# A change to a kernel

A Trainium2 kernel in Tile. Each change is traced through the code before it is run; then its result is given, and at the end why.

## The inputs

From the reference program:

~~~python
D_MODEL = 1024
BATCH = 1
SEQ = 128
DEPTH = 2
DEC_BATCH = 1
DEC_SEQ = 1024
PAST_LEN = 128
GRID_W = 64
RWKV_HEAD = 64
N_RWKV = 4
D_RWKV = N_RWKV * RWKV_HEAD
LORA_W = 64
LORA_A = 64
GN_EPS = 64e-5
MLA_HEADS = 8
MLA_NOPE = 64
MLA_ROPE = 32
MLA_V = 64
D_MLA = MLA_HEADS * MLA_V
Q_RANK = 256
KV_RANK = 128
ROPE_BASE = 10000.0
ROPE_PAIRS_AXIS = MLA_ROPE // 4
SOFTMAX_SCALE = (MLA_NOPE + MLA_ROPE) ** -0.5
Q_BLOCK = 128
LRU_BLOCKS = 4
LRU_BLOCK = 64
D_LRU = LRU_BLOCKS * LRU_BLOCK
CONV_W = 4
CONV_LEFT = 2
LRU_C = 8.0
IN_SIZES = (D_RWKV, D_RWKV, D_RWKV, D_RWKV, Q_RANK, KV_RANK, MLA_ROPE, D_MLA, D_LRU, D_LRU)
D_IN = sum(IN_SIZES)
D_MIX = D_RWKV + D_MLA + D_LRU
ALPHA = (2 * DEPTH) ** 0.25
OUT_INIT = (8 * DEPTH) ** -0.25
LN_EPS = 1e-5
kernel_name = "hybrid_rwkv7_mla_rglru_diffusion_step"
~~~

The reference program's inputs, by name, type and shape:

~~~text
x_prompt: float32 [1, 128, 1024]
x_sample: float32 [1, 1024, 1024]
state_rwkv: float32 [1, 2, 2, 4, 64, 64]
cache_mla_ckv: float32 [1, 2, 128, 128]
cache_mla_krope: float32 [1, 2, 128, 32]
state_lru: float32 [1, 2, 2, 256]
c: float32 [1, 1024]
c_ctx: float32 [1024]
w_mod: float32 [2, 1024, 3072]
b_mod: float32 [2, 3072]
w_in: float32 [2, 1024, 2464]
rw_w0: float32 [2, 2, 256]
rw_w1: float32 [2, 2, 1024, 64]
rw_w2: float32 [2, 2, 64, 256]
rw_a0: float32 [2, 2, 256]
rw_a1: float32 [2, 2, 1024, 64]
rw_a2: float32 [2, 2, 64, 256]
rw_kk: float32 [2, 256]
rw_ka: float32 [2, 256]
rw_rk: float32 [2, 4, 64]
rw_lnx_g: float32 [2, 256]
rw_lnx_b: float32 [2, 256]
mla_qnorm: float32 [2, 256]
mla_wuq: float32 [2, 256, 768]
mla_kvnorm: float32 [2, 128]
mla_wukv: float32 [2, 128, 1024]
lru_conv_w: float32 [2, 4, 256]
lru_conv_b: float32 [2, 256]
lru_wa: float32 [2, 2, 4, 64, 64]
lru_ba: float32 [2, 2, 256]
lru_wx: float32 [2, 2, 4, 64, 64]
lru_bx: float32 [2, 2, 256]
lru_lambda: float32 [2, 2, 256]
w_out: float32 [2, 1024, 1024]
ln_g: float32 [2, 1024]
ln_b: float32 [2, 1024]
~~~

## The kernel

This version passes the check below. Parts that the changes do not touch are left out, as marked.

~~~python
import math
from contextlib import ExitStack
import numpy as np
import concourse.bass as bass
import concourse.tile as tile
from concourse import bass_utils, mybir
from concourse._compat import with_exitstack
F32 = mybir.dt.float32
F32R = mybir.dt.float32r
AF = mybir.ActivationFunctionType
ALU = mybir.AluOpType
AX = mybir.AxisListType
ADD, SUB, MUL, POW, MAX = ALU.add, ALU.subtract, ALU.mult, ALU.pow, ALU.max
L = 2
D = 1024
NS = 1024
NP = 128
NT = NS + NP
NTILE = NT // 128
KT = D // 128
# ... lines 21 to 23 left out
H = 8
# ... lines 25 to 28 left out
SM_SCALE = 96 ** -0.5
LWS = -0.5 * math.exp(-0.5)
NKS = 128 + NS
CQ_AT = 4
ORDER = (2,3,8,0,1,4,5,6,7)
PROMPT_AT = ((0, 0), (9, 4))
XW = 1154
V_BM, V_W0, V_A0, V_KK, V_KA, V_RK, V_QN, V_KVN = 0, 24, 28, 32, 34, 36, 38, 40
# ... lines 37 to 42 stand in the diff
                  wukv_in, lruw_in, wout_in, st_in, ckvc_in, krc_in,
                  x_out, st_out, ckv_out, kr_out, lru_out, dbg=None, layers=L):
    nc = tc.nc
    dbg = dbg or {}
    PS = bass.MemoryType.PSUM
    cp = ctx.enter_context(tc.tile_pool(name="cp", bufs=1))
# ... lines 49 to 56 stand in the diff
        return sb.tile(shape, dt, name=f"{tag}_{uid[0]}", tag=tag, bufs=bufs or BUFS[tag])
    def shaped(v, shape):
        names = "abcdefg"[:len(shape) - 1]
        if len(names) == 1:
            return v
        return v.rearrange(f"p ({' '.join(names)}) -> p {' '.join(names)}", **dict(zip(names[:-1], shape[1:-1])))
    def W(tag, shape, dt=F32):
        n = int(np.prod(shape[1:]))
        return shaped(T(tag, [128, WORDS.get(tag, 512)], dt)[: shape[0], :n], shape)
    def cut(t, at, shape):
        return shaped(t[: shape[0], at:at + int(np.prod(shape[1:]))], shape)
    PB = {"a": 2, "b": 2, "pv": 1, "cx": 1, "rw": 2}
    def P(tag="a"):
        uid[0] += 1
        return pp.tile([128, 512], F32, name=f"ps_{tag}_{uid[0]}", tag=tag, bufs=PB[tag])
    dma = nc.sync.dma_start
    mm = nc.tensor.matmul
    act = nc.scalar.activation
    vtt, vts, vstt = nc.vector.tensor_tensor, nc.vector.tensor_scalar, nc.vector.scalar_tensor_tensor
    gtt = nc.gpsimd.tensor_tensor
    def tap(name, ap, idx=None):
        if name in dbg:
            dma(dbg[name] if idx is None else dbg[name][idx], ap)
# ... lines 80 to 92 left out
    two = cp.tile([128, 64], F32, name="two")
    nc.vector.memset(two, 2.0)
    def rsqrt(out, in_, n, eps, tag="sm"):
        t = T(tag, [128, 16])
        nc.vector.tensor_scalar(t[:, :n], in_, float(eps), None, op0=ADD)
        gtt(out, t[:, :n], nhalf.to_broadcast([128, n]), op=POW)
# ... lines 99 to 102 left out
    ct = T("sm", [128, 16])
    act(ct, cT.rearrange("p a b -> p (a b)"), AF.Tanh, scale=0.5)
    vstt(ct, ct, 1.0, cT.rearrange("p a b -> p (a b)"), ADD, MUL)
    nc.vector.tensor_scalar(cS[:, :, 0:2], ct.rearrange("p (a b) -> p b a", a=2), 0.5, None, op0=MUL)
    def dram(shape, name, bufs=1):
        uid[0] += 1
        return dr.tile(shape, F32, name=f"{name}_{uid[0]}", tag=name, bufs=bufs)
    x1_d = dram([NT, D], "x1_d")
    def mm3(ps, pairs):
        n = len(pairs)
        for i_, (ah, al, bh, bl) in enumerate(pairs):
            mm(ps, lhsT=ah, rhs=bh, start=i_ == 0, stop=False)
            mm(ps, lhsT=ah, rhs=bl, start=False, stop=False)
            mm(ps, lhsT=al, rhs=bh, start=False, stop=i_ == n - 1)
    def load_split(dst_h, dst_l, src):
        n = src.shape[2]
        for o in range(0, n, 128):
            m = min(128, n - o)
            for k in range(0, KT, 4):
                raw = W("kp", [128, 4, m])
                dma(raw, src[:, k:k + 4, o:o + m])
                nc.scalar.copy(dst_h[:, k:k + 4, o:o + m], raw)
                vtt(dst_l[:, k:k + 4, o:o + m], raw, dst_h[:, k:k + 4, o:o + m], op=SUB)
    def adaln_begin(l):
        vec = sb.tile([128, NV], F32, name=f"vec{l}", tag="vec", bufs=2)
        dma(vec, vec_in[l])
        modT = sb.tile([128, 16, 2], F32, name=f"modT{l}", tag="modT", bufs=2)
        return vec, modT, dram([2, D], "grow_d", 2)
    def adaln(l, ada, n0, n1, tag, half_=None, pt=None):
        vec, modT, gate_row = ada
        cw = 256 if tag == "t" else 128
        kw = KT if tag == "t" else 4
        for n in range(n0, n1):
            for o in range(0, 256, cw) if half_ is None else [128 * half_]:
                wm = [W(tag, [128, kw, cw]) for _ in range(KT // kw)]
                for i, w in enumerate(wm):
                    dma(w, wmod_in[l, n, :, kw * i:kw * i + kw, o:o + cw])
                ps = P(pt or "a")
# ... lines 141 to 147 stand in the diff
                if n < 8:
                    m0 = 2 * n + o // 128
                    for j in range(nj):
                        mm(pm[:, 2 * j:2 * j + 2], lhsT=row[:, 128 * j:128 * j + 128], rhs=sel, start=True, stop=True)
                    vtt(modT[:, m0:m0 + nj, :], pm[:, 0:2 * nj].rearrange("p (j s) -> p j s", s=2),
# ... lines 153 to 159 stand in the diff
            nc.vector.tensor_scalar(modT[:, 8:16, :], modT[:, 8:16, :], 1.0, None, op0=ADD)
    def first_weights(l):
        wh, wl = W("t", [128, KT, 288], F32R), W("t", [128, KT, 288], F32R)
        load_split(wh, wl, wtk_in[l, :, :, 0:288])
        return wh, wl
    ada = adaln_begin(0)
    adaln(0, ada, 0, 8, "t")
    w1 = first_weights(0)
    for l in range(layers):
# ... lines 169 to 172 left out
        hv = sb.tile([128, 24], F32, name=f"hv{l}", tag="hv", bufs=2)
# ... lines 174 to 178 left out
        nc.vector.tensor_scalar(omk, kah, -1.0, 1.0, op0=MUL, op1=ADD)
        sp = sb.tile([128, 24], F32, name=f"sp{l}", tag="sp", bufs=2)
        lam = vec[:, V_LAM:V_LAM + 4]
        y_, z_, z2, p_, m4sp = (sp[:, 4 * i:4 * i + 4] for i in range(5))
        nc.vector.tensor_scalar(p_, lam, -1.0, None, op0=MUL)
        vtt(y_, lam, p_, op=ALU.min)
        act(y_, y_, AF.Exp)
        nc.vector.tensor_scalar(z_, y_, 2.0, None, op0=ADD)
        nc.vector.reciprocal(z_, z_)
        vtt(z_, z_, y_, op=MUL)
        vtt(z2, z_, z_, op=MUL)
        nc.vector.memset(m4sp, 1.0 / 17.0)
        for n_ in (15, 13, 11, 9, 7, 5, 3, 1):
            vtt(m4sp, m4sp, z2, op=MUL)
            nc.vector.tensor_scalar(m4sp, m4sp, 1.0 / n_, None, op0=ADD)
        vtt(m4sp, m4sp, z_, op=MUL)
        nc.vector.tensor_scalar(p_, p_, 0.0, -4.0, op0=MAX, op1=MUL)
        vstt(m4sp, m4sp, -8.0, p_, MUL, ADD)
        Ub = {}
        xs_ = {}
        def load_x(i):
            xs_[i] = [W("rw2", [128, 512]) for _ in range(2)]
            for j in range(2):
                dma(xs_[i][j], (x_in if l == 0 else x1_d)[128 * i:128 * i + 128, 512 * j:512 * j + 512])
        def make_u(i):
            b, bt = divmod(i, 3)
            if b not in Ub:
                Ub[b] = W("t", [128, KT, BLK], F32R), W("t", [128, KT, BLK], F32R)
            s = 0 if i < NS // 128 else 1
            st = T("sm", [128, 16])
            xh = xs_[i]
            for j in range(2):
                nc.vector.bn_stats(st[:, 6 * j:6 * j + 6], xh[j])
            mv = T("sm", [128, 16])
            nc.vector.bn_aggr(mv[:, 0:2], st[:, 0:12].rearrange("p (a b) -> p a b", a=2))
            rsqrt(mv[:, 2:3], mv[:, 1:2], 1, LN_EPS)
            cs = slice(128 * bt, 128 * bt + 128)
# ... lines 216 to 246 left out
        def u_tile(i):
            h_, l_ = Ub[i // 3]
            cs = slice(128 * (i % 3), 128 * (i % 3) + 128)
# ... lines 250 to 254 left out
        for n_, i in enumerate(ORDER):
# ... lines 256 to 318 left out
        for i in range(NTILE):
# ... lines 320 to 340 left out
            for j in range(2):
                h_, l_ = (t_[:, 128 * bt:128 * bt + 128] for t_ in cqs[b % 2][j])
# ... lines 343 to 365 left out
        def lru_piece(f, p):
# ... lines 367 to 371 left out
            st = lru[f]
# ... lines 373 to 375 left out
            for e in range(2):
# ... lines 377 to 381 left out
                tr, a_, q_ = W("rw2", [128, n]), W("rw2", [128, n]), W("rw2", [128, n])
# ... lines 383 to 413 left out
        ada_todo = [(l, ada, n, h_) for n in range(8, 12) for h_ in range(2)] if l == 0 else []
# ... lines 415 to 422 left out
        for n_, t in enumerate(order):
# ... lines 424 to 429 left out
            for j in range(NBLK):
                ps = P("a")
                bs = slice(BLK * j, BLK * j + BLK)
                cs = slice(6 * j, 6 * j + 6)
# ... lines 434 to 466 left out
            if t == FT_R + 1:
# ... lines 468 to 472 left out
                inv = T("smr", [128, 36])
# ... lines 474 to 481 left out
                for f in range(2):
                    for jj in range(NBLK):
                        ib = W("rw2", [128, 3, 128])
                        for eo in range(2):
                            src = inv_d[3 * jj:3 * jj + 3, f, eo, :]
# ... lines 487 to 494 left out
            ada_todo = ada_todo[1:] if n_ >= 0 else ada_todo
# ... lines 496 to 511 left out
        kt = [shaped(t_[:, 0:2 * NKS].bitcast(F32R), [128, 2, NKS]) for t_ in ktT]
        def val(i):
            return V0[:, i, :] if i < 6 else V1[:, 512 * (i - 6):512 * (i - 5)] if i < 9 else Vp
        for i in range(10):
            ps = P("a")
            ks = slice(128 * i, 128 * i + 128)
            mm3(ps, [(ckvh[:, ks], ckvl[:, ks], wv[0], wv[1])])
            nc.scalar.copy(val(i), ps)
        ktp = [t_[:, 2 * NKS:2 * NKS + 512].bitcast(F32R) for t_ in ktT]
# ... lines 521 to 523 left out
        for n_, (k_, n) in enumerate(ktz):
# ... lines 525 to 529 left out
        for o, n, src in ((0, 128, krc_in[l]), (128, 512, krT_d[:, 128:640]), (640, 512, krT_d[:, 640:1152]), (NKS, 128, krT_d[:, NKS:NKS + 128])):
            raw = W("pe", [128, 512])
            dma(raw[64:96, :n], src)
            for b in range(2):
                if o < NKS:
                    dh, dl, rr = kt[b][64:96, 0, o:o + n], kt[b][64:96, 1, o:o + n], raw[64:96, :n]
                else:
                    dh, dl = (k_[64:96, 256 * b:256 * b + 256].rearrange("p (h t) -> p h t", h=2) for k_ in ktp)
                    rr = raw[64:96, None, :n].to_broadcast([32, 2, n])
                nc.scalar.copy(dh, rr)
                vtt(dl, rr, dh, op=SUB)
        w2 = sb.tile([128, 2, 256], F32, name=f"w2_{l}", tag="w2", bufs=1)
        dma(w2, w2_in[l])
        lnx = sb.tile([128, 2, 2, 64], F32, name=f"lnx{l}", tag="lnx", bufs=1)
        for eo in range(2):
# ... lines 545 to 547 left out
        sets = [T("t", [128, 3072]) for _ in range(3)]
        s3, s4, s5 = (T("t", [128, 3072]) for _ in range(3))
        wsets = []
        for i in range(3):
            wsets.append(dict(
                ezr=cut(sets[i], 0, [128, 2, 2, 2, 2, 2, 64]),
                bkt=cut(sets[i], 2048, [128, 2, 2, 2, 2, 64]),
                abr=cut(s3, 1024 * i, [128, 2, 2, 2, 64]),
                tt=cut(s3, 1024 * i + 512, [128, 2, 2, 2, 64])))
# ... lines 557 to 559 left out
        svs = [cut(s5, 256 + 512 * i, [128, 2, 2, 2, 64]) for i in range(2)]
        U8 = [128, 2, 4, 64]
        Of, Bd, BdT, HT = cut(s5, 1280, U8), cut(V1, 1536, U8), cut(V1, 2048, U8), cut(V1, 2560, U8)
# ... lines 563 to 567 left out
        fl3 = lambda t: t.rearrange("p a b c -> p (a b c)")
        flat = lambda t: t.rearrange("p a b -> p (a b)")
        def prep_window(w, fc, bc):
            w.update(fc=fc, bc=bc)
            ezr, bkt, abr = w["ezr"], w["bkt"], w["abr"]
            abz = w["abz"] = W("abz", [128, 2, 2, 2, 64])
# ... lines 574 to 577 left out
            S8 = [128, 2, 2, 2, 64]
            tw, ta = W("rw2", S8), W("rw2", S8)
            for d in range(2):
                pl = P("rw")
                plv = pl.rearrange("p (a s f t) -> p a s f t", a=2, s=2, f=2)
                rows = slice(64 * d, 64 * d + 64)
# ... lines 584 to 592 stand in the diff
            f8 = lambda t: t.rearrange("p d s f t -> p (d s f) t")
            lw_, Lc = tw, W("rw2", S8)
            nc.vector.tensor_scalar(fl(lw_), fl(tw), LWS, LWS, op0=MUL, op1=ADD)
            nc.vector.tensor_tensor_scan(f2(Lc)[:, 0], rst, f2(lw_)[:, 0], 0.0, op0=MUL, op1=ADD)
            nc.vector.tensor_tensor_scan(f2(Lc)[:, 1, ::-1], rst, f2(lw_)[:, 1, ::-1], 0.0, op0=MUL, op1=ADD)
            eLx, eL, eLm = W("rw2", S8), lw_, Lc
            gtt(fl(eLx), fl(Lc), fl(lw_), op=SUB)
            act(fl(eLx), fl(eLx), AF.Exp)
            act(fl(eL), fl(Lc), AF.Exp)
            act(fl(eLm), fl(Lc), AF.Exp, scale=-1.0)
            wc = w["wc"] = T("wc", [128, 2, 2, 2], bufs=4)
# ... lines 604 to 606 left out
            kx = W("rw2", S8)
            for f in range(2):
                act(f4(kx)[:, :, f, :], f4(ta)[:, :, f, :], AF.Identity, scale=kah[:, f:f + 1], bias=omk[:, f:f + 1])
            vtt(f4(kx), f4(kx), k4, op=MUL)
            t1 = ta
            vstt(t1.rearrange("p d s f t -> p (d s) (f t)"), t1.rearrange("p d s f t -> p (d s) (f t)"), 1.0,
                 nkk4.rearrange("p a f t -> p a (f t)"), ADD, MUL)
            bk8 = bk.rearrange("p d s f o t -> p (d s f) o t")
            vstt(bk8[:, :, 1, :], f8(t1), -0.5, f8(eLm), MUL, MUL)
            for eo in range(2):
                R_ = slice(64 * eo, 64 * eo + 64)
                ez = ezr[R_, eo].rearrange("p d s f z t -> p (d s) f z t")
                vtt(ez[:, :, :, 0, :], nkk4[R_], f4(eLx)[R_], op=MUL)
                gtt(ez[:, :, :, 1, :], r4[R_], f4(eL)[R_], op=MUL)
                vtt(bk8[R_, :, 2 - 2 * eo, :], f8(kx)[R_], f8(eLm)[R_], op=MUL)
            bkf = bk.rearrange("p d s f o t -> p d s f (o t)")
            for s in range(2):
                for eo in range(2):
                    pa = P("rw")
                    R_ = slice(64 * eo, 64 * eo + 64)
                    K_ = slice(64 * (1 - eo), 64 * (1 - eo) + 64)
                    o = 64 * (1 - eo)
                    pav = pa.rearrange("p (d f c) -> p d f c", d=2, f=2)
                    for d in range(2):
# ... lines 631 to 636 stand in the diff
                    nc.scalar.copy(abz[R_, :, s], pav[R_, :, :, 0:64])
                    nc.scalar.copy(abr[R_, :, s], pav[R_, :, :, 64:128])
            for d in range(2):
                v_ = abr[:, d].rearrange("p s f t -> p (s f) t")
                gtt(v_, v_, mask[:, d, None, 64:128].to_broadcast([128, 4, 64]), op=MUL)
            for eo in range(2):
                pb = P("rw")
                pbv = pb.rearrange("p (d s f k) -> p d s f k", d=2, s=2, f=2)
                R_ = slice(64 * eo, 64 * eo + 64)
                o = 64 * (1 - eo)
                for d in range(2):
# ... lines 648 to 653 stand in the diff
            for d in range(2):
                for eo in range(2):
                    R_ = slice(64 * eo, 64 * eo + 64)
                    dst = N_d[d, 0, eo, 0:64, :]
                    dma(bass.AP(tensor=dst.tensor, offset=dst.offset, ap=[[64, 64], [2 * 4160, 4], [1, 64]]),
                        abz[R_, d].rearrange("p s f t -> p (s f) t"))
                    gtt(Of[R_, d].rearrange("p a (b c) -> p a b c", b=4), abz[R_, d].rearrange("p s f (b c) -> p (s f) b c", b=4),
                        omask[R_, d, None, :, None].to_broadcast([64, 4, 4, 16]), op=MUL)
            for d in range(2):
                src = N_d[d, 0, 0, 0:1, 0:1]
                dma(U_[96 * d:96 * d + 32], bass.AP(tensor=src.tensor, offset=src.offset, ap=[[1040, 32], [64, 16], [1, 16]]))
# ... lines 665 to 667 left out
            for t in range(15, 0, -1):
# ... lines 669 to 671 left out
                vtt(X[0:64, 0:t, t:16], X[0:64, 0:t, t:16], tv, op=ADD)
            nc.scalar.copy(XO[0:32], X[0:32])
            nc.vector.tensor_copy(flat(XO)[32:64], flat(X)[32:64, ::-1])
            nc.scalar.copy(XO[64:96], X[0:32].rearrange("p a b -> p b a"))
            nc.vector.tensor_copy(XO[96:128], X[32:64, ::-1, ::-1].rearrange("p a b -> p b a"))
            X_d = dram([2, 2, 4, 2, 64, 16], "X_d", 2)
            dma(X_d.rearrange("o d a e i j -> (o d a e i j)").rearrange("(p x) -> p x", p=128), flat(XO))
            for o in (1, 0):
                for eo in range(2):
                    dma(Bdc[64 * eo:64 * eo + 64, o], X_d[o, :, :, eo].rearrange("d a i j -> i (d a) j"))
# ... lines 682 to 687 stand in the diff
                for d in range(2):
                    for a in range(4):
                        for eo in range(2):
# ... lines 691 to 701 stand in the diff
            for d, c in ((0, w["fc"][s]), (1, w["bc"][s])):
                for eo in range(2):
                    dma(sv[half_(1 - eo), eo, d], v_d[64 * c:64 * c + 64, eo])
        def set_state(st, ST):
            sv = st[2]
            nc.scalar.copy(sv[0:64, 0], ST[0:64])
            nc.scalar.copy(sv[64:128, 1], ST[64:128])
# ... lines 709 to 715 stand in the diff
            v4 = lambda t: t.rearrange("p (d f v) -> p d f v", d=2, f=2)
            pR, pY = v4(pX[:, 0:256]), v4(pX[:, 256:512])
            if s:
                pR, pY = pY, pR
            pS, pN = pR, pY
# ... lines 721 to 755 stand in the diff
            dma(y, yr_d[0, c0:c0 + n].rearrange("c p f -> p c f"))
            dma(y1, yr_d[1, c0:c0 + n].rearrange("c p f -> p c f"))
            vtt(y, y, y1, op=ADD)
            st = T("gst", [128, 8, 6], bufs=1)
            mv = T("gmv", [128, 8, 2], bufs=1)
            rs = T("smr", [128, 16])
            yv = y.rearrange("p c (f v) -> p (c f) v", f=2)
            for i_ in range(g):
                nc.vector.bn_stats(st[:, i_], yv[:, i_])
            for i_ in range(g):
                nc.vector.bn_aggr(mv[:, i_], st[:, i_:i_ + 1])
            rsqrt(rs[:, 0:g], mv[:, 0:g, 1], g, GN_EPS, "smr")
            for i_ in range(g):
                vts(yv[:, i_], yv[:, i_], mv[:, i_, 0:1], rs[:, i_:i_ + 1], op0=SUB, op1=MUL)
            y4 = y.rearrange("p c (f v) -> p c f v", f=2)
            vtt(y4, y4, lnx[:, 0, None].to_broadcast([128, n, 2, 64]), op=MUL)
            gtt(y4, y4, lnx[:, 1, None].to_broadcast([128, n, 2, 64]), op=ADD)
            vt = W("rw2", [128, n, 128])
            for eo in range(2):
                dma(vt[64 * eo:64 * eo + 64], v_d[64 * c0:64 * (c0 + n), eo].rearrange("(c t) f v -> t c (f v)", t=64))
# ... lines 776 to 786 stand in the diff
                    R_ = slice(64 * eo, 64 * eo + 64)
                    vtt(gt[R_], ptv[0:64, 0:n, eo], gt[R_], op=MUL)
                dma(yT_d[c0 // 2:(c0 + n) // 2, :, f, :].rearrange("i p t -> p i t"),
                    gt.rearrange("p c t -> p (c t)").rearrange("p (i t) -> p i t", t=128))
        wins = [((16, 17), (17, 16))] + [((2 * i, 2 * i + 1), (15 - 2 * i, 14 - 2 * i)) for i in range(8)]
        STp = new_state()
# ... lines 793 to 830 stand in the diff
            b = h % 2
            hs = slice(64 * h, 64 * h + 64)
# ... lines 833 to 838 stand in the diff
        def prompt_keys(g):
            ps = P("a")
# ... lines 841 to 846 stand in the diff
        for pair in qs_:
            for t_ in pair:
                nc.gpsimd.memset(t_[96:128].bitcast(F32), 0.0)
        def prep_unit(u):
            h, q0 = u["h"], u["q0"]
            qh, qo = qs_[u["i"] % 3]
            ql = qo[0:96].bitcast(F32)
            for d_, r0, n in ((qn_d, 0, 64), (qr_d, 64, 32)):
                if q0 < NS:
                    dma(ql[r0:r0 + n], d_[n * h:n * h + n, q0:q0 + 512])
                else:
                    dma(ql[r0:r0 + n].rearrange("p (h t) -> p h t", h=4), d_[n * h:n * (h + 4), q0:].rearrange("(h p) t -> p h t", h=4))
            nc.scalar.copy(qh[0:96], ql)
            gtt(qo[0:96], ql, qh[0:96], op=SUB)
            mx = T("sm", [128, 16])
            m1 = T("sm", [128, 16])
            if q0 < NS:
                for qt in range(4):
                    qc = qh[0:96, 128 * qt:128 * qt + 128]
# ... lines 866 to 871 stand in the diff
                    nc.vector.tensor_copy(mx[:, qt:qt + 1], sc[:, 511:512])
                ps = P("b")
# ... lines 874 to 879 stand in the diff
                ps = P("b")
# ... lines 881 to 935 stand in the diff
                for e in range(2):
# ... lines 937 to 943 stand in the diff
                    i0 = (q0 + 256 * e) // 128
                    dma(yT_d[i0:i0 + 2, r0:r0 + 64, 2 + h // 2, :].rearrange("i p t -> p i t"),
                        gm[64 * e:64 * e + 64].rearrange("p (i t) -> p i t", t=128))
            else:
                dma(yT_d[NTILE - 1, :, 2 + h // 2:4 + h // 2, :], gm.rearrange("p (f t) -> p f t", f=2))
        us = [dict(h=h, q0=q0) for h in range(H) for q0 in (0, 512)]
        for at, h in PROMPT_AT:
# ... lines 951 to 975 stand in the diff
                    tt_ = W("pe", [128, 4, 128])
                    dma(tt_, yT_d[i, :, 4 * j:4 * j + 4])
                    dma(dbg["yT"][l, i, :, 4 * j:4 * j + 4], tt_)
        wo_h = [W("t", [128, 3, D], F32R) for _ in range(3)]
        wo_l = [W("t", [128, 3, D], F32R) for _ in range(3)]
        for k in range(KT):
            for j in range(2):
                raw = W("kp", [128, 512])
                js = slice(512 * j, 512 * j + 512)
                dma(raw, wout_in[l, 128 * k:128 * k + 128, js])
                nc.scalar.copy(wo_h[k // 3][:, k % 3, js], raw)
# ... lines 987 to 992 left out
        for s in range(2):
            dma(gb[:, s], gate_row[s:s + 1].to_broadcast([128, D]))
            gtt(gb[:, s], gb[:, s], lgb[:, 2], op=ADD)
        if l + 1 < layers:
            w1 = first_weights(l + 1)
        for i in ORDER:
            s = 0 if i < NS // 128 else 1
            yh, yl = [], []
            for j in range(2):
                yr = W("pe", [128, 4, 128])
                dma(yr, yT_d[i, :, 4 * j:4 * j + 4])
                h_, l_ = W("q", [128, 4, 128], F32R), W("kp", [128, 4, 128], F32R)
                nc.scalar.copy(h_, yr)
                gtt(l_, yr, h_, op=SUB)
                yh.append(h_)
                yl.append(l_)
            st = T("sm", [128, 16])
            zt = []
            for j in range(2):
                js = slice(512 * j, 512 * j + 512)
                xt = W("rw2", [128, 512])
                dma(xt, (x_in if l == 0 else x1_d)[128 * i:128 * i + 128, js])
                ps = P("a")
                mm3(ps, [(yh[k // 4][:, k % 4], yl[k // 4][:, k % 4], wo_h[k // 3][:, k % 3, js], wo_l[k // 3][:, k % 3, js]) for k in range(KT)])
                z = W("rw2", [128, 512])
                vtt(z, ps, gb[:, s, js], op=MUL)
                vstt(z, xt, ALPHA, z, MUL, ADD)
                nc.vector.bn_stats(st[:, 6 * j:6 * j + 6], z)
                zt.append(z)
            mv = T("sm", [128, 16])
            nc.vector.bn_aggr(mv[:, 0:2], st[:, 0:12].rearrange("p (a b) -> p a b", a=2))
            rsqrt(mv[:, 2:3], mv[:, 1:2], 1, LN_EPS)
            for j in range(2):
                js = slice(512 * j, 512 * j + 512)
# ... lines 1027 to 1031 left out
def _consts():
# ... lines 1033 to 1046 left out
    inv = (np.float32(10000.0) ** (-np.arange(8, dtype=np.float32) / np.float32(8))).astype(np.float32)
    row = np.repeat(np.arange(NS // 64), 64).astype(np.float32)
# ... lines 1049 to 1059 left out
def _layout(x_prompt, x_sample, state_rwkv, cache_mla_ckv, cache_mla_krope, state_lru, c, c_ctx,
# ... lines 1061 to 1063 left out
    A = np.asarray
    C = np.ascontiguousarray
# ... lines 1066 to 1075 left out
    kp = lambda w: w.reshape(w.shape[:-2] + (KT, 128, w.shape[-1])).swapaxes(-3, -2)
# ... lines 1077 to 1097 left out
    st = A(state_rwkv)[0].reshape(L, 2, 2, 2, 64, 64)
    st = C(st.transpose(0, 3, 5, 1, 2, 4).reshape(L, 128, 2, 2, 64))
# ... lines 1100 to 1110 left out
_OUTS = [(NT, D), (L, 128, 2, 2, 64), (L, 128, 128), (L, 128, 32), (L, 128, 4)]
def kernel(**inputs):
# ... lines 1113 to 1115 left out
    for name, a in zip(_NAMES, _layout(**inputs)):
        arrays[f"in_{name}_dram"] = a
        args.append(nc.dram_tensor(f"in_{name}_dram", a.shape, mybir.dt.from_np(a.dtype), kind="ExternalInput").ap())
    for i, shape in enumerate(_OUTS):
        args.append(nc.dram_tensor(f"out_{i}_dram", shape, F32, kind="ExternalOutput").ap())
# ... lines 1121 to 1123 left out
    x, st, ckv, kr, lru = (np.asarray(r.results[0][f"out_{i}_dram"]) for i in range(len(_OUTS)))
    st = st.reshape(L, 2, 64, 2, 2, 64).transpose(0, 3, 4, 1, 5, 2).reshape(1, L, 2, 4, 64, 64)
    lru = lru.reshape(L, 128, 2, 2).transpose(0, 2, 3, 1).reshape(1, L, 2, 256)
    return (x[NS:][None], x[:NS][None], np.ascontiguousarray(st), ckv[None], kr[None], np.ascontiguousarray(lru))
~~~

## The check

Each version is built for the chip and then run in the instruction-level simulator with its race detector on. The run must end, and the outputs must be finite and agree with the reference within bounds. A version can fail by a data race, a semaphore race, a deadlock, NaN or inf, wrong values, a read of memory that it has not written, or a refusal by the build. The simulator fills memory that was never written with NaN and refuses most reads of bytes that still belong to an earlier tile. Tile gives a tile its slot at its first write; tiles of one tag take their slots in the order in which the code first writes them, while other ready work may be reordered; a deadlock over slots is found when the kernel is built. The race detector takes semaphore waits and drains, with what follows from them, as order. Queue order serves between TensorE's matmuls and transposes, except in the row-tile case below; on another engine it does not order a compute instruction's write after an earlier compute instruction's read, whatever the distance. It also counts as data races, when nothing orders them, two engines on one PSUM bank and 32-partition quadrant, reads included; two matmuls from different row tiles of one tiling mode into one bank and quadrant; and two Pool instructions in which different Q7 cores both read or both write the same 16 partitions, the cores being counted from each operand's start partition. A wait on an engine's compute instruction covers its earlier compute instructions. Most reads of SBUF or PSUM bytes last written under another tensor's name are refused, padding included.

## Change 1, to the kernel above

~~~diff
--- before.py
+++ after.py
@@ -37,6 +37,28 @@
 V_CW, V_CB, V_BA, V_BX, V_LAM, V_H0, NV = 41, 49, 51, 55, 59, 63, 67
 C_ID, C_MASK, C_RST, C_SEL, C_HALF, C_KCOS, C_KSIN, C_OM, C_BM, NC_ = 0, 128, 384, 640, 642, 644, 788, 932, 940, 944
 FT_LW, FT_LA, FT_K, FT_R, FT_G, FT_XL, FT_GL, FT_GM, NFT = 0, 1, 2, 4, 6, 8, 10, 12, 16
+LAT_PREP, LAT_INV, LAT_C1, LAT_C2, LAT_C3, LAT_MAX = 14.0, 22.0, 1.0, 0.9, 1.8, 1.5
+def interleave(streams):
+    now, ready = 0.0, {i: 0.0 for i in range(len(streams))}
+    while ready:
+        blocked = set()
+        while ready:
+            can = [i for i in ready if i not in blocked]
+            go = [i for i in can if ready[i] <= now]
+            if not go:
+                now = min(ready[i] for i in can)
+                continue
+            try:
+                r = next(streams[go[0]])
+            except StopIteration:
+                del ready[go[0]]
+                continue
+            if r is None:
+                blocked.add(go[0])
+                continue
+            now += r[0]
+            ready[go[0]] = now + r[1]
+            break
 @with_exitstack
 def hybrid_kernel(ctx: ExitStack, tc: tile.TileContext, x_in, cT_in, kc_in, rope_in, vec_in,
                   bgate_in, lnx_in, lngb_in, kvrow_in, wmod_in, wft_in, wtk_in, w2_in, wuq_in,
@@ -49,8 +71,8 @@
     sb = ctx.enter_context(tc.tile_pool(name="sb", bufs=1))
     dr = ctx.enter_context(tc.tile_pool(name="dr", bufs=1, space=bass.MemoryType.DRAM))
     pp = ctx.enter_context(tc.tile_pool(name="pp", bufs=1, space=PS))
-    BUFS = {"t": 10, "rw2": 8, "q": 6, "pe": 4, "ls": 2, "ep": 2, "kp": 5, "mxb": 1, "sm": 6, "smr": 2, "abz": 2}
-    WORDS = {"t": 3072, "rw2": 516, "ep": 256}
+    BUFS = {"t": 10, "rw2": 8, "q": 6, "pe": 4, "ls": 2, "ep": 2, "kp": 5, "mxb": 1, "ar": 2, "sm": 6, "smr": 2, "abz": 2}
+    WORDS = {"t": 3072, "rw2": 516, "ep": 256, "ar": 128}
     uid = [0]
     def T(tag, shape, dt=F32, bufs=None):
         uid[0] += 1
@@ -141,7 +163,7 @@
                 for k in range(KT):
                     g = k % 4
                     mm(ps[32 * g:32 * g + 32, :cw], lhsT=cS[:, k, :], rhs=wm[k // kw][:, k % kw, :], start=k < 4, stop=k >= 4)
-                row = W("ep", [128, cw])
+                row = W("ep" if tag == "t" else "ar", [128, cw])
                 nc.vector.tensor_copy(row, ps[:, :cw])
                 pm = P(pt or "rw")
                 nj = cw // 128
@@ -153,7 +175,7 @@
                         vec[:, V_BM + m0:V_BM + m0 + nj, None].to_broadcast([128, nj, 2]), op=ADD)
                 else:
                     mm(pm[0:2, :cw], lhsT=sel, rhs=row, start=True, stop=True)
-                    gr = W("ep", [128, cw])
+                    gr = W("ep" if tag == "t" else "ar", [128, cw])
                     nc.vector.tensor_copy(gr[0:2], pm[0:2, :cw])
                     dma(gate_row[:, 256 * (n - 8) + o:256 * (n - 8) + o + cw], gr[0:2])
         if n1 == 8 and half_ != 0:
@@ -584,9 +606,11 @@
                 for a in range(2):
                     for f in range(2):
                         mm(plv[:, a, :, f, :], lhsT=w2[rows, a, 128 * f:128 * f + 128], rhs=hid[rows, :, a, :], start=True, stop=True)
+                yield 0.86, 0.0
                 for f in range(2):
                     act(tw[:, d, :, f, :], plv[:, 0, :, f, :], AF.Tanh, bias=hv[:, 2 * d + f:2 * d + f + 1], scale=0.5)
                     act(ta[:, d, :, f, :], plv[:, 1, :, f, :], AF.Tanh, bias=hv[:, 4 + 2 * d + f:5 + 2 * d + f], scale=0.5)
+            yield 0.0, LAT_PREP
             fl = lambda t: t.rearrange("p d s f t -> p (d s f t)")
             f2 = lambda t: t.rearrange("p d s f t -> p d (s f t)")
             f4 = lambda t: t.rearrange("p d s f t -> p (d s) f t")
@@ -631,6 +655,7 @@
                         for f in range(2):
                             mm(pav[:, d, f, :], lhsT=bkf[R_, d, s, f, o:o + 128], rhs=ezr[R_, eo, d, s, f].rearrange("p z t -> p (z t)"),
                                start=True, stop=True)
+                    yield 0.86, 0.6
                     for d in range(2):
                         vtt(ezr[K_, eo, d, s].rearrange("p f z t -> p f (z t)"), pav[K_, d],
                             mask[K_, d, None, :].to_broadcast([64, 2, 128]), op=MUL)
@@ -648,6 +673,7 @@
                     for s in range(2):
                         for f in range(2):
                             nc.tensor.transpose(pbv[:, d, s, f, :], bkf[R_, d, s, f, o:o + 128], ident[R_, R_])
+                yield 0.86, 0.5
                 nc.scalar.copy(bkt[:, eo], pbv)
         def invert(w):
             abz, tt = w["abz"], w["tt"]
@@ -682,6 +708,7 @@
             for o, t_, ttt in ((1, BdT, vtt), (0, Bd, gtt)):
                 ttt(t_.rearrange("p d a (b j) -> p (d a) b j", b=4), Bdc[:, o, :, None, :].to_broadcast([128, 8, 4, 16]),
                     bmask[:, None, :, None].to_broadcast([128, 8, 4, 16]), op=MUL)
+            yield 0.0, LAT_INV
             def product(lhsT, rhs):
                 ps = P("rw")
                 pv_ = ps.rearrange("p (d a t) -> p d a t", d=2, a=4)
@@ -691,11 +718,14 @@
                             R_ = slice(64 * eo, 64 * eo + 64)
                             mm(pv_[R_, d, a], lhsT=lhsT[R_, d, a], rhs=rhs[R_, d, a], start=True, stop=True)
                 return pv_
-            nc.scalar.copy(HT, product(Of, BdT))
+            p_ = product(Of, BdT)
+            yield 1.7, 1.1
+            nc.scalar.copy(HT, p_)
             Y1, Y2 = Of, BdT
-            vtt(fl3(Y1), fl3(product(HT, Bd)), fl3(Bd), op=ADD)
-            vtt(fl3(Y2), fl3(product(HT, Y1)), fl3(Bd), op=ADD)
-            vtt(tt.rearrange("p d s f t -> p (d s f t)"), fl3(product(HT, Y2)), fl3(Bd), op=ADD)
+            for src, dst in ((Bd, fl3(Y1)), (Y1, fl3(Y2)), (Y2, tt.rearrange("p d s f t -> p (d s f t)"))):
+                p_ = product(HT, src)
+                yield 1.7, 1.1
+                vtt(dst, fl3(p_), fl3(Bd), op=ADD)
         half_ = lambda eo: slice(64 * eo, 64 * eo + 64)
         def load_v(st):
             w, s, sv = st
@@ -709,7 +739,7 @@
         def new_state():
             return T("st", [128, 2, 2, 64], bufs=3)
         pX = P("cx")
-        def chain(st, ST, nxt):
+        def chain(st, ST, nxt, out):
             w, s, sv = st
             ezr, bkt, abr, tt = w["ezr"], w["bkt"], w["abr"], w["tt"]
             units = [(d, f) for d in range(2) for f in range(2)]
@@ -721,35 +751,38 @@
             for d, f in units:
                 for eo in range(2):
                     mm(pR[half_(eo), d, f, :], lhsT=ezr[:, eo, d, s, f, 0, :], rhs=sv[:, eo, d, f, :], start=True, stop=True)
-            rs = T("rs", [128, 2, 2, 64], bufs=1)
-            nc.vector.tensor_copy(rs, pR)
             for d, f in units:
                 for eo in range(2):
                     mm(pY[half_(eo), d, f, :], lhsT=ezr[:, eo, d, s, f, 1, :], rhs=sv[:, eo, d, f, :], start=True, stop=True)
+            yield 1.7, LAT_C1
+            rs = T("rs", [128, 2, 2, 64], bufs=1)
+            nc.vector.tensor_copy(rs, pR)
             ys = T("ys", [128, 2, 2, 64], bufs=2)
             nc.scalar.copy(ys, pY)
             for d, f in units:
                 for eo in range(2):
                     h_ = half_(eo)
                     mm(pS[h_, d, f, :], lhsT=tt[h_, d, s, f, :], rhs=rs[h_, d, f, :], start=True, stop=True)
+            yield 0.86, LAT_C2
             nc.vector.tensor_copy(sv[0:64, 0], pS[0:64])
             nc.scalar.copy(sv[64:128, 1], pS[64:128])
             for d, f in units:
                 for eo in range(2):
                     mm(pN[half_(eo), d, f, :], lhsT=bkt[:, eo, d, s, f, :], rhs=sv[:, eo, d, f, :], start=True, stop=True)
+            for d, f in units:
+                for eo in range(2):
+                    h_ = half_(eo)
+                    mm(pR[h_, d, f, :], lhsT=abr[h_, d, s, f, :], rhs=sv[h_, eo, d, f, :], start=True, stop=True)
+            yield 1.7, LAT_C3
             SN = new_state()
             vtt(SN, pN, ST, op=ADD)
             vtt(SN, SN, w["wc"][:, :, s, :, None].to_broadcast([128, 2, 2, 64]), op=MUL)
             if nxt is not None:
                 set_state(nxt, SN)
-            for d, f in units:
-                for eo in range(2):
-                    h_ = half_(eo)
-                    mm(pR[h_, d, f, :], lhsT=abr[h_, d, s, f, :], rhs=sv[h_, eo, d, f, :], start=True, stop=True)
             vtt(ys, pR, ys, op=ADD)
             for d, c in ((0, w["fc"][s]), (1, w["bc"][s])):
                 dma(yr_d[d, c], ys[:, d].rearrange("p f v -> p (f v)"))
-            return SN
+            out.append(SN)
         def group_norm(c0, n):
             g = 2 * n
             y, y1 = W("rw2", [128, n, 128]), W("rw2", [128, n, 128])
@@ -776,11 +809,13 @@
             vt8 = vt.rearrange("p c (f v) -> p (c f) v", f=2)
             gtt(vt8, vt8, bon[:, c0:c0 + n].rearrange("p c f -> p (c f)")[:, :, None].to_broadcast([128, g, 64]), op=MUL)
             vtt(yv, yv, vt8, op=ADD)
+            yield 0.0, 16.0
             for f in range(2):
                 pt = P("rw")
                 ptv = pt.rearrange("p (c e t) -> p c e t", c=4, e=2)
                 for c in range(n):
                     nc.tensor.transpose(pt[0:64, 128 * c:128 * c + 128], y4[:, c, f], ident)
+                yield 0.45, 1.0
                 gt = W("rw2", [128, n, 64])
                 dma(gt.rearrange("p c t -> p (c t)"), gate_d[f, :, 64 * c0:64 * (c0 + n)])
                 for eo in range(2):
@@ -793,38 +828,47 @@
         nc.vector.memset(STp, 0.0)
         STs = new_state()
         dma(STs, st_in[l])
-        def prep(i):
-            prep_window(wsets[i % 3], *wins[i])
-        prep(0)
-        steps = {0: (wsets[0], 0, svs[0])}
-        load_v(steps[0])
-        set_state(steps[0], STp)
-        invert(wsets[0])
-        prep(1)
-        for i in range(9):
-            for s in range(2):
-                q = 2 * i + s
+        done = dict(prep=0, inv=0, chain=0, unit=0, mprep=0)
+        def prep_stream():
+            for i in range(9):
+                while done["chain"] < i - 2:
+                    yield None
+                yield from prep_window(wsets[i % 3], *wins[i])
+                done["prep"] += 1
+        def invert_stream():
+            for i in range(9):
+                while done["prep"] <= i:
+                    yield None
+                yield from invert(wsets[i % 3])
+                done["inv"] += 1
+        def chain_stream():
+            out = [STp]
+            st = None
+            for q in range(18):
+                i, s = divmod(q, 2)
+                while done["inv"] <= i or done["prep"] <= min(i + 1, 8):
+                    yield None
+                if st is None:
+                    st = (wsets[0], 0, svs[0])
+                    load_v(st)
+                    set_state(st, STp)
                 nxt = None
                 if q < 17:
-                    nxt = steps[q + 1] = (wsets[(q + 1) // 2 % 3], (q + 1) % 2, svs[(q + 1) % 2])
+                    nxt = (wsets[(q + 1) // 2 % 3], (q + 1) % 2, svs[(q + 1) % 2])
                     load_v(nxt)
-                if i == 0:
-                    STp = chain(steps[q], STp, nxt if s == 0 else None)
-                    if s == 1:
-                        dma(st_out[l], STp)
-                        set_state(nxt, STs)
-                else:
-                    STs = chain(steps[q], STs, nxt)
-            if i + 2 < 9:
-                prep(i + 2)
-            if i + 1 < 9:
-                invert(wsets[(i + 1) % 3])
-            if i == 6:
-                group_norm(16, 2)
-                group_norm(4, 4)
-                group_norm(8, 4)
-        group_norm(0, 4)
-        group_norm(12, 4)
+                yield from chain(st, out[-1], None if q == 1 else nxt, out)
+                if q == 1:
+                    dma(st_out[l], out[-1])
+                    set_state(nxt, STs)
+                    out.append(STs)
+                st = nxt
+                if s == 1:
+                    done["chain"] += 1
+        def norm_stream():
+            for c0, n, w in ((16, 2, 1), (4, 4, 7), (8, 4, 7), (0, 4, 9), (12, 4, 9)):
+                while done["chain"] < w:
+                    yield None
+                yield from group_norm(c0, n)
         if dbg.get("stop") == "rwkv":
             continue
         def keys(h):
@@ -833,6 +877,7 @@
             for o in range(0, NKS, 384):
                 ps = P("a")
                 mm3(ps[0:64, :384], [(wk_h[:, hs], wk_l[:, hs], ckvh[:, o:o + 384], ckvl[:, o:o + 384])])
+                yield 0.49, 0.3
                 dh, dl = (kt[b][0:64, e, o:o + 384] for e in range(2))
                 nc.scalar.copy(dh, ps[0:64, :384])
                 vtt(dl, ps[0:64, :384], dh, op=SUB)
@@ -841,6 +886,7 @@
             for j in range(4):
                 hs = slice(64 * (4 * g + j), 64 * (4 * g + j) + 64)
                 mm3(ps[0:64, 128 * j:128 * j + 128], [(wk_h[:, hs], wk_l[:, hs], ckvh[:, NKS:], ckvl[:, NKS:])])
+            yield 1.3, 1.6
             nc.scalar.copy(ktp[0][0:64], ps[0:64])
             vtt(ktp[1][0:64], ps[0:64], ktp[0][0:64], op=SUB)
         qs_ = [(W("q", [128, 512], F32R), W("q", [128, 512], F32R)) for _ in range(3)]
@@ -866,6 +912,7 @@
                     p0, p1 = P("b"), P("b")
                     mm(p1, lhsT=qc, rhs=kt[h % 2][0:96, 0, 512:1024], start=True, stop=True)
                     mm(p0, lhsT=qc, rhs=kt[h % 2][0:96, 0, 0:512], start=True, stop=True)
+                    yield 0.43, LAT_MAX
                     sc = W("mxb", [128, 512])
                     nc.scalar.copy(sc, p1)
                     nc.vector.tensor_tensor_scan(sc, p0, sc, -3e38, op0=MAX, op1=MAX)
@@ -874,6 +921,7 @@
                 for qt in range(4):
                     cs = slice(128 * qt, 128 * qt + 128)
                     mm(ps[:, cs], lhsT=qh[0:96, cs], rhs=kt[h % 2][0:96, 0, 1024:NKS], start=True, stop=True)
+                yield 0.43, 1.2
                 nc.vector.tensor_reduce(mx[:, 4:8], ps.rearrange("p (a b) -> p a b", a=4), axis=AX.X, op=MAX)
                 vtt(m1[:, 0:4], mx[:, 0:4], mx[:, 4:8], op=MAX)
             else:
@@ -881,55 +929,64 @@
                 for qt in range(4):
                     cs = slice(128 * qt, 128 * qt + 128)
                     mm(ps[:, cs], lhsT=qh[0:96, cs], rhs=ktp[0][0:96, cs], start=True, stop=True)
+                yield 0.43, 1.0
                 nc.vector.tensor_reduce(m1[:, 0:4], ps.rearrange("p (a b) -> p a b", a=4), axis=AX.X, op=MAX)
             nqt = 4
             pt = P("b")
             nc.tensor.transpose(pt[0:nqt, 0:128], m1[:, 0:nqt], ident)
+            yield 0.1, 0.5
             mr = T("mr", [128, 128], F32R, bufs=2)
             nc.scalar.mul(mr[0:nqt], pt[0:nqt, 0:128], -1.0)
             for qt in range(nqt):
                 dma(qh[96:97, 128 * qt:128 * qt + 128].bitcast(F32), mr[qt:qt + 1].bitcast(F32))
             u["qh"], u["qo"] = qh, qo
-        def attend(u):
+        def scores(u, j):
             h, q0, qh, qo = (u[n] for n in ("h", "q0", "qh", "qo"))
             smp = q0 < NS
-            nkt = NKS // 128 if smp else 1
-            if smp:
-                parts = [(256 * e, 64 * e, 0, 256) for e in range(2)]
+            ks = slice(128 * j, 128 * j + 128)
+            ps = P("a")
+            for cs in [slice(0, 512)] if smp else [slice(128 * q_, 128 * q_ + 128) for q_ in range(4)]:
+                kh, kl = (kt[h % 2][:, e, ks] if smp else ktp[e][:, cs] for e in range(2))
+                mm3(ps[:, cs], [(kh, kl, qh[:, cs], qo[:, cs])])
+            yield 0.65, 0.0
+            pe = u["pe", j] = W("pe", [128, 512])
+            act(pe, ps, AF.Exp, scale=SM_SCALE)
+        def weigh(u, j):
+            h, smp = u["h"], u["q0"] < NS
+            if j == 0:
+                u["parts"] = [(256 * e, 64 * e, 0, 256) for e in range(2)] if smp else \
+                    [(128 * j_, 64 * (j_ % 2), 128 * (j_ // 2), 128) for j_ in range(4)]
+                u["pv"] = P("pv")
+            pv, pe = u["pv"], u["pe", j]
+            for t0, r, c, n in u["parts"]:
+                hh = h if smp else h + t0 // 128
+                mm(pv[r:r + 64, c:c + n], lhsT=val(j if smp else 9)[:, 64 * hh:64 * hh + 64], rhs=pe[:, t0:t0 + n],
+                   start=j == 0, stop=j == u["n"] - 1)
+            yield 0.48, 0.0
+            if j == 0:
+                u["ls"] = pe
             else:
-                parts = [(128 * j, 64 * (j % 2), 128 * (j // 2), 128) for j in range(4)]
-            pv = P("pv")
-            ls = None
-            for j in range(nkt):
-                ks = slice(128 * j, 128 * j + 128)
-                ps = P("a")
-                for cs in [slice(0, 512)] if smp else [slice(128 * q_, 128 * q_ + 128) for q_ in range(4)]:
-                    kh, kl = (kt[h % 2][:, e, ks] if smp else ktp[e][:, cs] for e in range(2))
-                    mm3(ps[:, cs], [(kh, kl, qh[:, cs], qo[:, cs])])
-                pe = W("pe", [128, 512])
-                act(pe, ps, AF.Exp, scale=SM_SCALE)
-                for t0, r, c, n in parts:
-                    hh = h if smp else h + t0 // 128
-                    mm(pv[r:r + 64, c:c + n], lhsT=val(j if smp else 9)[:, 64 * hh:64 * hh + 64], rhs=pe[:, t0:t0 + n],
-                       start=j == 0, stop=j == nkt - 1)
-                if ls is None:
-                    ls = pe
-                else:
-                    sum_ = W("ls", [128, 512]) if j == 1 else ls
-                    gtt(sum_, ls, pe, op=ADD)
-                    ls = sum_
-            o_ = W("ep", [128, 256])
-            nc.scalar.copy(o_, pv[:, 0:256])
+                sum_ = W("ls", [128, 512]) if j == 1 else u["ls"]
+                gtt(sum_, u["ls"], pe, op=ADD)
+                u["ls"] = sum_
+            if j == u["n"] - 1:
+                u["o"] = W("ep", [128, 256])
+                nc.scalar.copy(u["o"], pv[:, 0:256])
+        def finish(u):
+            h, q0 = u["h"], u["q0"]
+            smp = q0 < NS
             pl = P("b")
             for qt in range(4):
-                mm(pl[:, qt:qt + 1], lhsT=ls[:, 128 * qt:128 * qt + 128], rhs=two[:, 0:1], start=True, stop=True)
+                mm(pl[:, qt:qt + 1], lhsT=u["ls"][:, 128 * qt:128 * qt + 128], rhs=two[:, 0:1], start=True, stop=True)
+            yield 0.86, 1.0
             rl = T("sm", [128, 16])
             nc.vector.reciprocal(rl[:, 0:4], pl[:, 0:4])
             pr = P("b")
-            for t0, r, c, n in parts:
+            for t0, r, c, n in u["parts"]:
                 for o in range(0, n, 128):
                     qt = (t0 + o) // 128
                     mm(pr[r:r + 64, c + o:c + o + 128], lhsT=rl[:, qt:qt + 1].to_broadcast([128, 64]), rhs=ident, start=True, stop=True)
+            yield 0.53, 0.0
             gm = W("ep", [128, 256])
             r0 = 64 * (h % 2)
             if smp:
@@ -937,7 +994,7 @@
                     dma(gm[64 * e:64 * e + 64], gate_d[4 + h // 2, r0:r0 + 64, q0 + 256 * e:q0 + 256 * e + 256])
             else:
                 dma(gm.rearrange("p (f t) -> p f t", f=2), gate_d[4 + h // 2:6 + h // 2, :, NS:].rearrange("f p t -> p f t"))
-            gtt(gm, gm, o_, op=MUL)
+            gtt(gm, gm, u["o"], op=MUL)
             vtt(gm, pr[:, 0:256], gm, op=MUL)
             if smp:
                 for e in range(2):
@@ -951,25 +1008,44 @@
             us.insert(at, dict(h=h, q0=NS))
         for i, u in enumerate(us):
             u["i"] = i
-        def prepare(i):
-            u = us[i]
-            if u["q0"] == 0:
-                keys(u["h"])
-            elif u["q0"] == NS:
-                prompt_keys(u["h"] // 4)
-            prep_unit(u)
-        prepare(0)
-        prepare(1)
-        for i, u in enumerate(us):
-            if i + 2 < len(us):
-                prepare(i + 2)
-            k_ = len(ada_todo) // (len(us) - i) + (len(ada_todo) % (len(us) - i) > 0)
-            todo, ada_todo = ada_todo[:k_], ada_todo[k_:]
-            for l_, a_, n, h_ in todo[:1]:
-                adaln(l_, a_, n, n + 1, "kp", h_, "pv")
-            attend(u)
-            for l_, a_, n, h_ in todo[1:]:
-                adaln(l_, a_, n, n + 1, "kp", h_, "pv")
+            u["n"] = NKS // 128 if u["q0"] < NS else 1
+        def mprep_stream():
+            for i, u in enumerate(us):
+                while done["unit"] < i - 2:
+                    yield None
+                if u["q0"] == 0:
+                    yield from keys(u["h"])
+                elif u["q0"] == NS:
+                    yield from prompt_keys(u["h"] // 4)
+                yield from prep_unit(u)
+                done["mprep"] += 1
+        def attend_stream(todo):
+            tiles = [(u, j) for u in us for j in range(u["n"])]
+            late = []
+            for n_ in range(len(tiles) + 2):
+                if n_ < len(tiles):
+                    u, j = tiles[n_]
+                    while done["mprep"] <= u["i"]:
+                        yield None
+                    yield from scores(u, j)
+                for g in [g for at_, g in late if at_ == n_]:
+                    yield from g
+                if n_ >= 2:
+                    u, j = tiles[n_ - 2]
+                    yield from weigh(u, j)
+                    if j == u["n"] - 1:
+                        done["unit"] += 1
+                        late.append((n_ + (3 if u is us[-1] or us[u["i"] + 1]["n"] > 1 else 1), finish(u)))
+                        k_ = -(-len(todo) // (len(us) - u["i"]))
+                        for l_, a_, n, h_ in todo[:k_]:
+                            adaln(l_, a_, n, n + 1, "kp", h_, "pv")
+                            yield 1.5, 0.0
+                        todo = todo[k_:]
+            for at_, g in late:
+                yield from g
+        streams = [chain_stream(), invert_stream(), prep_stream(), norm_stream(), mprep_stream(), attend_stream(ada_todo)]
+        with tc.manual_schedule(engines={nc.tensor.engine}):
+            interleave(streams)
         if "yT" in dbg:
             for i in range(NTILE):
                 for j in range(2):
~~~

### Trace

1. Hunks in diff order.
- Latency constants and `interleave`: a Python round-robin over generators, with no device access.
- `BUFS`/`WORDS`: new tag "ar", 2 slots of 128 words.
- `adaln`: `row` and `gr` move from "ep" to "ar" when the tag is not "t".
- `prep_window`, `invert`, `chain`, `group_norm`: yields added. `chain` moves the `abr` matmuls ahead of `SN` and appends its result to `out`.
- Driver: four streams gated by `done`.
- `keys`, `prompt_keys`, `prep_unit`: yields added. `attend` splits into `scores`, `weigh` and `finish`, with weigh two tiles behind.
- Driver: `mprep_stream`, `attend_stream`, and `manual_schedule` on the tensor engine, so TensorE keeps trace order.

2. "ar": with tag "kp", `cw` is 128, so `row` [128,128] and `gr` fit 128 words. `row` is written by `tensor_copy` from `ps[:, :cw]` before the matmuls read it, and only `gr[0:2]` is read. Growth is 1 KiB per partition. The total cannot be formed, since allocations stand in omitted lines.

3. `interleave`: could `min(...)` meet an empty list? That needs every remaining stream blocked. Chain at window i needs prep ≥ min(i+2, 9) and inv ≥ i+1. Prep(i+1) needs chain ≥ i-1, which holds. Norm thresholds 1, 7, 7, 9, 9 are reached. Mprep unit i needs unit ≥ i-2, and attend at unit i needs mprep ≥ i+1. No cycle of flags exists.

4. `wsets[i % 3]`: prep(3) rewrites set 0 and waits for chain ≥ 1, so window 0 has been traced. Prep(8) waits for chain ≥ 6, so window 5 is finished. `fc`, `bc`, `wc` and `abz` in the dict are replaced only then. `wc` has 4 slots, and wc(i-4) is finished by then. `abz` has 2 slots: abz(i) needs the reads of invert(i-2), which are DMA and Pool work in its first chunk. They overwrite `Of`, last read by products of invert(i-3). Chain of window i-3 is done, so those products precede prep(i) on TensorE. No cycle through TensorE follows.

5. `chain` order. At s=0, `pS` is `pR` (columns 0-255) and `pN` is `pY` (256-511) of the one "cx" bank. Does the moved `abr` product overwrite `pS` before it is read? The two copies into `sv` come earlier in the trace, so Tile orders them first. It then writes `pR` while `pN` awaits `vtt(SN, pN, ST)`: other columns, and each matmul is a complete group. By the Trainium skill's PSUM page, `first_mm` clears bits and not data, so `pN` survives. The DVE read and the PE write in one bank are serialized by Tile's bank tracker. At s=1 the halves swap, and the old `pN` was read before the step ended.

6. State chain: q=0 uses `STp` from `out[0]`. At q=1 `chain` gets None for `nxt`, then `dma(st_out[l], out[-1])`, `set_state(nxt, STs)` and `out.append(STs)`, so q=2 starts from `STs`. At q=17 `nxt` is None. "st" has 3 slots, and live at once are STs, ST and SN. `load_v(nxt)` writes the `svs` half last used at q-1. Same values as the serial loop.

7. "rw" has 2 banks and three streams, each with one outstanding. A third writer waits for a reader on ACT or DVE. `pl` is read into `tw`/`ta`, `pb` into `bkt`, products into `HT`, `Y1`, `Y2`, `tt`, and `pt` into `gt`. Could an "rw2" slot block such a reader? Norm keeps `y` across its 16 us yield until its transposes. Prep's printed tiles are tw, ta, Lc, eLx and kx: five, plus y, y1 and vt makes eight of 8 slots. Omitted lines near `prep_window` may add holders (`hid`, `r4`, `k4`, `nkk4`). y1 releases through DVE alone, vt through Pool and DVE. The printed lines show no excess; the rest is not decidable here.

8. Queries and keys. `qs_[i % 3]`: unit 3 waits for unit ≥ 1, so scores of unit 0 are traced. `kt[h % 2]`: keys(2) at i=5 needs units 0..2 done, and h=0 ends at i=2. keys(4) at i=10 needs 0..7, and h=2 ends at 6. keys(5) at i=12 needs 0..9, and h=3 ends at 8. `ktp`: prompt_keys(1) at i=9 needs 0..6, and its earlier reader was unit 0. All close.

9. "pv", one bank: `u["pv"]` opens at j=0, and adaln uses "pv" only after the last j, once `u["o"]` is copied. "ep": o(0) at step 2, gm(0) at step 5, next o at step 11. For unit 8 the following prompt unit makes the delay 1, so its `gm` precedes o(9). "ls": unit end at n, next `sum_` at n+2, finish at n+3, 2 slots. "sm" holds mx, m1, rl of 6.

10. "pe", 4 slots: tile n is written at step n and read by weigh at n+2. A prompt unit keeps `u["ls"] = pe` until `finish`. Unit 0 is tile 0, weighed at step 2, with finish due at step 5. So `act` for tile 4 needs slot 0, freed by the `pl` matmuls traced after scores(5). Does that stop TensorE? scores(5) takes the "a" bank of tile 3, whose exp has slot 3. weigh(2) and weigh(3) need slots 2 and 3 only. So `pl` is reached, unless a `keys` tile of tag "a" falls between scores(5) and `pl`: ps4 and ps5 would hold both banks, and it would deadlock.

11. That window by hand. Prep yields to 1.72. prompt_keys and prep_unit(0) end near 6.65. keys(0) runs to about 9.4 and prep_unit(1) to 19.3. scores(1) goes at 20.3, scores(2) at 22.2, and weigh(0) ends at 24.6. Prep_unit(2) still has qt3, the last "b" product and the transpose to come. With one adaln of 1.5, scores(5) ends near 32.5 and mprep is next ready at 32.55, with the transpose and not keys. With none, scores(5) ends near 31.0 and mprep is ready at 31.5. So keys(1) falls after `pl`.

12. The same at unit 9 (tile 73, weigh step 75, finish 78). When unit reaches 9 at step 74, mprep starts unit 11, about 11 to 14 us. keys(5) then follows for about 3 us. Attend reaches scores(78) after about 9 to 12 us of its own and mprep's work, stretched by the recurrence streams. The times lie near each other. A hit needs keys to be ready exactly at the one yield after scores(78); hand arithmetic does not place it there.

13. "b": mprep holds p0 and p1, and finish takes pl and pr. Their readers are ACT and DVE operations whose slots ("mxb", "sm", "mr", "ep") do not wait on later TensorE work, so no cycle arises.

14. Weighing: dataflow, flags, slot reuse and PSUM use close. The riskiest access is the exp into "pe" after a prompt unit, closed by finish being traced right after scores at delay 3. A slot deadlock through `keys`, or through "rw2" with `y` held, remains the main alternative. The forecast is a pass.

Verdict before the run: it passes the check (chance of passing: 66 in 100).

### Result

The version passed the check.

## Why change 1 passed

A near version deadlocked:

~~~text
DeadlockException: Deadlock detected!
Tile ep_1468_9313 (needed by I-9314, InstDMACopy from kernel.py::994) is waiting for a slot of tag 'ep' of pool 'sb' (bufs=2); all of that tag's slots are held by ep_1413_9066, ep_1436_9179.
Tile kp_1568_9711 (needed by I-9713, InstDMACopy from kernel.py::161) is waiting for a slot of tag 'kp' of pool 'sb' (bufs=5); all of that tag's slots are held by kp_1518_9529, kp_1519_9530, kp_1567_9710, kp_681_3985, kp_682_3986.
Tile ps_b_1487_9385 (needed by I-9386, InstMatmult from kernel.py::913) is waiting for a slot of tag 'b' of pool 'pp' (bufs=2); all of that tag's slots are held by ps_b_1466_9302, ps_b_1482_9363.
[cut]
~~~

From that version to this one:

~~~diff
--- before.py
+++ after.py
@@ -1036,5 +1036,5 @@
                     if j == u["n"] - 1:
                         done["unit"] += 1
-                        late.append((min(n_ + 3, len(tiles) + 1), finish(u)) if n_ < len(tiles) + 1 else (n_, finish(u)))
+                        late.append((n_ + (3 if u is us[-1] or us[u["i"] + 1]["n"] > 1 else 1), finish(u)))
                         k_ = -(-len(todo) // (len(us) - u["i"]))
                         for l_, a_, n, h_ in todo[:k_]:
~~~

The place that decides is tag "ep" with two slots. `weigh` fills one with `u["o"]`. That slot is freed only by `gtt(gm, gm, u["o"], op=MUL)`, which needs `gm`, also from "ep". Unit 8 ends with tile 72, weighed at step 74; unit 9 is a prompt unit of one tile, tile 73, weighed at step 75. With `n_ + 3` for every unit but the last, `o` of unit 9 is written before `gm` of unit 8, so two `o` tiles hold both slots and neither can be released.

The near version's message says this: "ep_1468_9313 (needed by I-9314, InstDMACopy" waits while ep_1413_9066 and ep_1436_9179 hold both slots. These are likely `gm` of unit 8 and the `o` tiles of units 8 and 9. The waits on "b" and "kp" likely follow from it.

The only changed line makes the delay 1 when `us[u["i"] + 1]["n"] > 1` is false. `finish` of unit 8 then comes at step 75, and the late generators run before `weigh` in a step, so `gm` precedes `o` of unit 9. Unit 0 may keep 3: its `o` comes at step 2, `gm` at 5, the next `o` at 11. The rule, first-write order within a tag, is the checker's statement of Tile; the message confirms the slot count.

On a chip. No chip run of this version is shown, and a pass in the simulator leaves that open.

The trace in hindsight. Step 9 decided it: "its `gm` precedes `o(9)`" is the line the near version lacked, though step 14 names the "pe" exp as riskiest. Step 10 is false in "`act` for tile 4 needs slot 0". Slots come from a free pool: tile 2 is j == 1 of unit 1, so `gtt(sum_, u["ls"], pe, op=ADD)` in its weigh at step 4 releases the slots of tiles 1 and 2, before `finish` at step 5. The `keys` window of steps 11 and 12 therefore tests a wait that does not exist, and step 14 is false where it says that the "pe" exp is closed by `finish`: that `gtt` closes it. Step 1 is false in "round-robin": `go[0]` takes the first ready stream in list order, so earlier streams have priority. Step 7 rested on left-out lines; the result settles its "rw2" doubt for the build and simulator.

To carry over. When serial units become a software pipeline, write out the first-write order of each tag across the shortest unit: a tile held until a later tile of the same tag is written must not have the next unit's tile come between them, unless the tag has a slot to spare.
